# A change to a kernel

A Trainium2 kernel in Tile for eight cores. Each change is traced through the code before it is run; then its result is given, and at the end why.

## The inputs

From the reference program:

~~~python
D_MODEL = 1024
BATCH = 1
SEQ = 512
DEPTH = 2
GRID_W = 64
CTX_LEN = 256
N_MIXERS = 2
N_MLA = (DEPTH + 1) // 2
N_HYENA = DEPTH // 2
MLA_HEADS = 16
QK_NOPE = 64
QK_ROPE = 32
QK_DIM = QK_NOPE + QK_ROPE
V_HEAD = 64
Q_LORA = 512
KV_LORA = 256
ROPE_THETA = 10000.0
Q_BLOCK = 128
HY_BANDS = 16
HY_POS_DIM = 1 + 2 * HY_BANDS
HY_FILTER_HIDDEN = 64
HY_DECAY_SLOW = math.log(100.0) / 1.5
HY_DECAY_FAST = math.log(100.0) / 0.3
HY_FILTER_INIT = 0.02
D_FF = 2816
EPS = 1e-6
F32 = jnp.float32
kernel_name = 'hybrid_mla_hyena_prefix_dit'
~~~

The reference program's inputs, by name, type and shape, before any split over the cores:

~~~text
x: bfloat16 [1, 512, 1024]
c: bfloat16 [1, 1024]
ctx: bfloat16 [1, 256, 1024]
c_ctx: bfloat16 [1024]
mod_w: bfloat16 [2, 1024, 6144]
mod_b: bfloat16 [2, 6144]
norm_mix_g: bfloat16 [2, 1024]
norm_ffn_g: bfloat16 [2, 1024]
mla_w_dq: bfloat16 [1, 1024, 512]
mla_g_q: bfloat16 [1, 512]
mla_w_uq: bfloat16 [1, 512, 1536]
mla_w_dkv: bfloat16 [1, 1024, 288]
mla_g_kv: bfloat16 [1, 256]
mla_w_uk: bfloat16 [1, 256, 1024]
mla_w_uv: bfloat16 [1, 256, 1024]
mla_w_o: bfloat16 [1, 1024, 1024]
hy_w_in: bfloat16 [1, 1024, 3072]
hy_b_in: bfloat16 [1, 3072]
hy_conv_w: bfloat16 [1, 3, 3072]
hy_conv_b: bfloat16 [1, 3072]
hy_f_w1: bfloat16 [1, 33, 64]
hy_f_b1: bfloat16 [1, 64]
hy_f_freq1: bfloat16 [1, 64]
hy_f_w2: bfloat16 [1, 64, 64]
hy_f_b2: bfloat16 [1, 64]
hy_f_freq2: bfloat16 [1, 64]
hy_f_w3: bfloat16 [1, 64, 2048]
hy_decay: bfloat16 [1, 1024]
hy_d_bias: bfloat16 [1, 1024]
hy_w_out: bfloat16 [1, 1024, 1024]
hy_b_out: bfloat16 [1, 1024]
ffn_w_up: bfloat16 [2, 1024, 5632]
ffn_conv_w: bfloat16 [2, 3, 5632]
ffn_conv_b: bfloat16 [2, 5632]
ffn_w_down: bfloat16 [2, 2816, 1024]
final_g: bfloat16 [1024]
~~~

## The kernel

This version passes the check below. Parts that the changes do not touch are left out, as marked.

~~~python
import math
import ml_dtypes
import numpy as np
import concourse.bass as bass
from concourse import mybir
BF = mybir.dt.bfloat16
HF = mybir.dt.float16
F32 = mybir.dt.float32
I32 = mybir.dt.int32
ACT = mybir.ActivationFunctionType
ALU = mybir.AluOpType
AX = mybir.AxisListType
GROUP = [list(range(8))]
RANKS = ("core_a", "core_b", "hbm")
L = 512
# ... lines 16 to 36 left out
def _rope_table(copies, scale=1.0):
# ... lines 38 to 52 left out
def kernel(tc, ins, outs):
    nc = tc.nc
    pid = nc.partition_id()
    V, S, T, G, D = nc.vector, nc.scalar, nc.tensor, nc.gpsimd, nc.sync
# ... lines 57 to 65 left out
    zf_d = nc.inline_tensor(np.concatenate([zhi, _bf(zfeat - zhi.astype(np.float32))], axis=0), name="zf_d")
    tv_d = nc.inline_tensor(_f32(-tvec.reshape(4, 128).T), name="tv_d")
    id_d = nc.inline_tensor(_bf(np.eye(128)), name="id_d")
    import contextlib
    with contextlib.ExitStack() as st:
        wp = st.enter_context(tc.sbuf_pool(name="wp", bufs=1))
        wk = st.enter_context(tc.sbuf_pool(name="wk", bufs=1))
# ... lines 73 to 76 left out
        def sb(shape, dt, name, tag=None, bufs=None, pool=None):
            return (pool or wk).tile(list(shape), dt, name=name, tag=tag or name, bufs=bufs)
        def pt(shape, name, dt=F32, tag="b", bufs=None):
            bufs = bufs or cur["b"]
            return cur["p"].tile(list(shape), dt, name=name, tag=tag, bufs=bufs)
        def gate(load, after):
            tc.add_manual_dep(load.ins, after.ins.name,
                              mybir.DependencyInfo(mybir.DependencyClass.Sync, mybir.DependencyReason.DATA),
                              reason="load phase")
        cT = sb([128, 2], BF, "cT", pool=wp)
        D.dma_start(out=cT[:, 0:1], in_=ins["c"][0].rearrange("(p k) -> p k", k=1))
        D.dma_start(out=cT[:, 1:2], in_=ins["c_ctx"][:].rearrange("(p k) -> p k", k=1))
        modw = ins["mod_w"]
        mwa = sb([128, 2048], BF, "mwa", pool=wp)
        D.dma_start(out=mwa[:], in_=modw[0, :, 0:2048])
        epst = sb([128, 1], F32, "epst")
# ... lines 93 to 95 left out
        xc = sb([96, 1024], BF, "xc", pool=wp)
        S.dma_start(out=xc[0:64, :], in_=ins["x"][0])
        S.dma_start(out=xc[64:96, :], in_=ins["ctx"][0])
        ident = sb([128, 128], BF, "ident", pool=wp)
        G.dma_start(out=ident[:], in_=id_d[:])
        rows2 = sb([118, 128], BF, "rows2", pool=wp)
        G.dma_start(out=rows2[0:96, :], in_=ins["mod_b"][:, :].rearrange("d (m p) -> (d m) p", p=128))
        G.dma_start(out=rows2[96:112, :], in_=ins["norm_mix_g"][:, :].rearrange("d (m p) -> (d m) p", p=128))
        G.dma_start(out=rows2[112:116, :], in_=ins["mla_g_q"][0].rearrange("(m p) -> m p", p=128))
        G.dma_start(out=rows2[116:118, :], in_=ins["mla_g_kv"][0].rearrange("(m p) -> m p", p=128))
        identh = sb([128, 128], HF, "identh", pool=wp)
        rows4 = sb([32, 128], BF, "rows4", pool=wp)
        wdkv = sb([128, 8, 288], BF, "wdkv", pool=wp)
# ... lines 109 to 111 left out
        wuk = sb([128, 2, 128], BF, "wuk", pool=wp)
# ... lines 113 to 116 left out
        def loads_latent(after):
            def ld(o, i, q=D):
                gate(q.dma_start(out=o, in_=i), after)
            ld(wdq[:, 0:4, :], ins["mla_w_dq"][0].rearrange("(k p) n -> p k n", p=128)[:, 0:4, :])
            ld(wdq[:, 4:8, :], ins["mla_w_dq"][0].rearrange("(k p) n -> p k n", p=128)[:, 4:8, :])
            ld(ropek[64:128, :], rope_d[:, bass.ds(pid * 64, 64)])
            ld(wuk[:], ins["mla_w_uk"][0].rearrange("(k p) n -> p k n", p=128))
# ... lines 124 to 129 stand in the diff
        V.memset(rows1[:], 0.0)
        wup = [sb([128, 8, 2 * FF], BF, f"wup{l}", pool=wp) for l in range(2)]
        wdn = [sb([128, 3, 1024], BF, f"wdn{l}", pool=wp) for l in range(2)]
        tv = sb([128, 4], F32, "tv", pool=wp)
        decb = sb([128, 128], BF, "decb", pool=wp)
        win = sb([128, 8, 3, 128], BF, "win", pool=wp)
        wout = sb([128, 8, 1024], BF, "wout", pool=wp)
        fw1b = sb([66, 64], BF, "fw1b", pool=wp)
        fcol = sb([64, 4], BF, "fcol", pool=wp)
        zf = sb([66, L], BF, "zf", pool=wp)
        fw2b = sb([64, 64], BF, "fw2b", pool=wp)
        fw3b = sb([64, 2, 128], BF, "fw3b", pool=wp)
        def load_ffn(l, after):
            src = ins["ffn_w_up"][l].rearrange("(k p) n -> p k n", p=128)
            for hh in range(2):
                for ag in range(2):
                    gate(D.dma_start(out=wup[l][:, 4 * hh:4 * hh + 4, FF * ag:FF * ag + FF],
                                     in_=src[:, 4 * hh:4 * hh + 4, bass.ds(pid * FF + 2816 * ag, FF)]), after)
            gate(D.dma_start(out=wdn[l][:, 0:2, :], in_=ins["ffn_w_down"][l, 0:256].rearrange("(k p) n -> p k n", p=128)), after)
            gate(D.dma_start(out=wdn[l][0:96, 2, :], in_=ins["ffn_w_down"][l, 256:352]), after)
# ... lines 150 to 172 stand in the diff
            cw, cb = ins["ffn_conv_w"], ins["ffn_conv_b"]
            for ag in range(2):
                base = pid * FF + ag * 2816
                ld(rows1[12 * ag:12 * ag + 12, :], cw[:, :, bass.ds(base, 256)].rearrange("l t (j p) -> l t j p", p=128))
                ld(rows1[24 + 6 * ag:30 + 6 * ag, 0:96], cw[:, :, bass.ds(base + 256, 96)])
                ld(rows1[36 + 4 * ag:40 + 4 * ag, :], cb[:, bass.ds(base, 256)].rearrange("l (j p) -> l j p", p=128))
                ld(rows1[44 + 2 * ag:46 + 2 * ag, 0:96], cb[:, bass.ds(base + 256, 96)])
            ld(rows1[48:57, :], ins["hy_conv_w"][0].rearrange("t (g c) -> t g c", g=3)[:, :, bass.ds(pid * 128, 128)])
# ... lines 181 to 195 stand in the diff
            tlk = [sb([128, 4, L], BF, f"tlk{i}", pool=wp, tag=("mwa", "wdkv")[i]) for i in range(2)]
            for i in range(2):
                ld(tlk[i][:], cs_lk[i].rearrange("(k p) n -> p k n", p=128))
            for g in range(3):
                ld(win[:, :, g, :], ins["hy_w_in"][0].rearrange("(k p) n -> p k n", p=128)[:, :, bass.ds(pid * 128 + 1024 * g, 128)])
            tkl_t = sb([128, 2, 4, L], BF, "tkl", pool=wp, tag="wdq")
# ... lines 202 to 212 stand in the diff
        V.memset(ones[:], 1.0)
        onesm = sb([128, 128], BF, "onesm", pool=wp)
        V.memset(onesm[:], 1.0 / 1024.0)
        def preload(func, ap):
            S.activation(warm[:, 0:1], ap, func, scale=0.0, bias=1.0)
# ... lines 218 to 223 left out
        def bc_tok(v, k, t):
            return v.unsqueeze(1).to_broadcast([128, k, t])
# ... lines 226 to 233 left out
        def open_cc(outs_, n_):
            ctx = tc.collective(replica_groups=GROUP, shared_outs=outs_, sems=n_)
            return ctx, ctx.__enter__()
        def send(cc, i, dst, src, **pat):
            inc = cc.remote_dma_broadcast_einops(dst, src, remote_sem=cc.sems[i], **pat)
            cc.wait_inc(cc.sems[i], inc, acquire=[dst])
        kT = [sb([97, 768], HF, f"kT{h}") for h in range(2)]
        va = sb([128, 6, 2, 65], HF, "va")
        pkv = sb([128, 3, 96], HF, "pkv")
        wkpe = sb([128, 8, 128], BF, "wkpe", pool=wp)
        V.memset(wkpe[:, :, 0:64], 0.0)
        V.memset(pkv[:, 2, :], 0.0)
        for h in range(2):
            V.memset(kT[h][96:97, :], 1.0)
        V.memset(va[:, :, :, 64:65], 1.0)
# ... lines 249 to 255 stand in the diff
        for k in range(8):
            mm = T.transpose(xtp[:, k, :], xc[:, 128 * k:128 * k + 128], ident[0:96, 0:96])
            if k == 0:
                loads_dkv(mm)
        sq = sb([128, 8, 96], BF, "sq")
        S.activation(sq[:], xtp[:], ACT.Square, scale=1.0 / 32.0)
        preload(ACT.Sqrt, sq[0:1, 0, 0:1])
        def modmm(w, ntile, nc_, name):
            p = pt([128, ntile, nc_], name + "p", tag="m", bufs=1)
            for m in range(ntile):
                T.matmul(p[:, m, :], lhsT=w[:, 128 * m:128 * m + 128], rhs=sc[:, 0:nc_], start=True, stop=True)
            o = sb([128, ntile * nc_], F32, name)
            cp = V.tensor_copy(o[:], p[:].rearrange("p m c -> p (m c)"))
            return o, cp
        def mod_sum(g, n_, name):
            o = sb([128, n_], F32, name)
            V.tensor_reduce(o[:], g[:].rearrange("p r n -> p n r"), axis=AX.X, op=ALU.add)
            return o
        ma, cp = modmm(mwa, 16, 2, "ma")
# ... lines 275 to 279 left out
        xT = sb([128, 8, 96], F32, "xT")
        V.tensor_copy(xT[:], xtp[:])
        r0 = rsqrt(ssp[:], 128, 96, "r0")
        v2 = transpose_rows(rows2, 118, "v2", S)
        gmix = [v2[:, 96 + 8 * l:104 + 8 * l] for l in range(2)]
        gq = v2[:, 112:116]
        gkv = v2[:, 116:118]
# ... lines 287 to 292 stand in the diff
        V.tensor_tensor(A0[:], mga[:, 8:16, :], bc_feat(gb1[:], 8, 2), ALU.add)
# ... lines 294 to 305 stand in the diff
            for a in range(2):
                G.tensor_scalar(d[:, :, a, 0, :], s[:, :, a, 1, :], -1.0, None, ALU.mult)
                G.tensor_copy(d[:, :, a, 1, :], s[:, :, a, 0, :])
# ... lines 309 to 317 stand in the diff
        for m in range(2):
            S.activation(sqkv[:, m, :], kvp[m][:], ACT.Square, scale=1.0 / 16.0)
        skv = pt([128, 96], "skv", tag="m", bufs=1)
# ... lines 321 to 324 left out
        V.tensor_tensor(tk1[64:96, :], kvp[2][64:96, 0:64], ropek[64:96, :], ALU.mult)
        V.tensor_tensor(tk2[64:96, :], kvp[2][96:128, 0:64], ropek[96:128, :], ALU.mult)
        rkv = rsqrt(skv[:], 128, 96, "rkv")
# ... lines 328 to 334 stand in the diff
            for k in range(8):
                T.matmul(cqp[:, m, :], lhsT=wdq[:, k, 128 * m:128 * m + 128], rhs=hT[:, k, 0:64],
                         start=k == 0, stop=k == 7)
        sqq = sb([128, 4, 64], BF, "sqq")
        S.activation(sqq[:], cqp[:], ACT.Square, scale=1.0 / math.sqrt(512.0))
        sqp = pt([128, 64], "sqp", tag="m", bufs=1)
        for m in range(4):
            T.matmul(sqp[:], lhsT=ones[:], rhs=sqq[:, m, :], start=m == 0, stop=m == 3)
        rq = rsqrt(sqp[:], 128, 64, "rq")
        preload(ACT.Exp, sqq[0:1, 0, 0:1])
        pq = sb([128, 4, 64], HF, "pq")
# ... lines 346 to 352 stand in the diff
            G.tensor_copy(wq[:, :, 0, 64 * h:64 * h + 64], wuq[:, :, 96 * h:96 * h + 64])
            G.tensor_copy(wq[:, :, 1, 32 * h:32 * h + 32], wuq[:, :, 96 * h + 64:96 * h + 96])
            rot_cols(wq[:, :, 1, 64 + 32 * h:96 + 32 * h], wuq[:, :, 96 * h + 64:96 * h + 96])
        knp = pt([128, 2, 512], "knp", tag="w", bufs=2)
        for m in range(2):
            T.matmul(knp[:, 0, :], lhsT=wuk[:, m, :], rhs=kvall[:, m, 0:512], start=m == 0, stop=m == 1)
# ... lines 359 to 370 left out
        qT = [sb([97, L], HF, f"qT{h}", tag="t1", bufs=5) for h in range(2)]
# ... lines 372 to 374 left out
        for m in range(4):
            T.matmul(qn[:], lhsT=wq[:, m, 0, :], rhs=qall[:, :, m, :], start=m == 0, stop=m == 3)
        t1 = sb([64, L], HF, "tq1", tag="t1", bufs=5)
        t2 = sb([64, L], HF, "tq2", tag="t1", bufs=5)
        V.tensor_tensor(t1[:], qpe[0:64, :], rope[0:64, :], ALU.mult)
        V.tensor_tensor(t2[:], qpe[64:128, :], rope[64:128, :], ALU.mult)
        for h in range(2):
# ... lines 382 to 393 stand in the diff
        def score(h, qt):
            sp = pt([128, 2, 512], f"sp{h}{qt}", tag="w", bufs=2)
            lq = qT[h][0:96, 128 * qt:128 * qt + 128]
            T.matmul(sp[:, 0, :], lhsT=lq, rhs=kT[h][0:96, 0:512], start=True, stop=True)
            T.matmul(sp[:, 1, 0:256], lhsT=lq, rhs=kT[h][0:96, 512:768], start=True, stop=True)
            V.tensor_reduce(nm[:, h, qt:qt + 1], sp[:].rearrange("p a b -> p (a b)")[:, 0:768], axis=AX.X,
                            op=ALU.max, negate=True)
        def maxrow(h, qt):
            if qt == 0:
# ... lines 403 to 409 stand in the diff
            stp = pt([128, L], f"st{h}{j}")
            T.matmul(stp[:], lhsT=kT[h][:, 128 * j:128 * j + 128], rhs=qT[h][:], start=True, stop=True)
            S.activation(pT[h][:, j, :], stp[:], ACT.Exp)
        def values(h):
            op = pt([128, 4, 65], f"op{h}", tag="m", bufs=1)
            for qt in range(4):
                for j in range(6):
                    T.matmul(op[:, qt, :], lhsT=pT[h][:, j, 128 * qt:128 * qt + 128], rhs=va[:, j, h, :], start=j == 0, stop=j == 5)
# ... lines 418 to 433 stand in the diff
        score(1, 2)
        probs(0, 2)
        score(1, 3)
        for j in range(3, 6):
            probs(0, j)
        for qt in range(4):
            maxrow(1, qt)
        probs(1, 0)
        probs(1, 1)
        probs(1, 2)
# ... lines 444 to 449 stand in the diff
        fwin = sb([128, 4, 128], F32, "fwin")
        for lt in range(4):
            S.activation(fwin[:, lt, :], dab[:], ACT.Exp, scale=tv[:, lt:lt + 1])
        otp = pt([128, L], "otp", HF)
        for qt in range(4):
# ... lines 455 to 461 stand in the diff
        gffn = [v4[:, 8 * l:8 + 8 * l] for l in range(2)]
        gfin = v4[:, 16:24]
        bout = v4[:, 24:32]
        mod0 = sb([128, 48], F32, "mod0")
        V.tensor_tensor(mod0[:, 16:48], mod_sum(mgb8, 32, "mgbs")[:], v2[:, 16:48], ALU.add)
        tapA = v1[:, 0:24].rearrange("p (a l t j) -> p a l t j", a=2, l=2, t=3)
# ... lines 468 to 476 left out
        s3h = sb([128, 3], F32, "s3h")
# ... lines 478 to 483 left out
        def make_A(mod, base, g, name):
            A = sb([128, 8], F32, name)
            V.scalar_tensor_tensor(A[:], mod[:, base:base + 8], 1.0, g, ALU.add, ALU.mult)
            return A
        def shift_vec(mod, base, name):
            o = sb([128, 8], HF, name)
            V.tensor_copy(o[:], mod[:, base:base + 8])
            return o
        def residual_norm(produce, xin, gate_, A, cc, s0, halls, rall, name):
            xo = sb([128, 8, 64], F32, name, tag="xres", bufs=2)
            sp = pt([128, 64], name + "sp", tag="m", bufs=1)
            sqs = []
            def stat(c):
                for mm in range(2):
                    T.matmul(sp[:], lhsT=onesm[:], rhs=sqs[c][:, mm, :], start=c == 0 and mm == 0, stop=c == 3 and mm == 1)
            for c in range(4):
                p = produce(c)
                if c:
                    stat(c - 1)
                xa = sb([128, 2, 64], HF, f"{name}a{c}", tag="xa", bufs=4)
                for mm in range(2):
                    m = 2 * c + mm
                    V.scalar_tensor_tensor(xo[:, m, :], p[:, mm, :], gate_[:, m:m + 1], xin[:, m, :], ALU.mult, ALU.add)
                    S.mul(xa[:, mm, :], xo[:, m, :], A[:, m:m + 1])
                s2 = sb([128, 2, 64], BF, f"{name}q{c}", tag="nsq", bufs=2)
                V.tensor_tensor(s2[:], xo[:, 2 * c:2 * c + 2, :], xo[:, 2 * c:2 * c + 2, :], ALU.mult)
                sqs.append(s2)
                send(cc, s0 + c, halls[c][:], xa[:], repeat="R p m t -> S p R m t")
            stat(3)
            r = rsqrt(sp[:], 128, 64, name + "r")
            send(cc, s0 + 4, rall[:], r[:, 0:64], repeat="R p t -> S p R t")
            return xo
        def out_proj(src, w, name):
            def produce(c):
                p = pt([128, 2, 64], f"{name}p{c}")
                for mm in range(2):
                    m = 2 * c + mm
                    for k in range(8):
                        T.matmul(p[:, mm, :], lhsT=w[:, k, 128 * m:128 * m + 128], rhs=src[:, k, :], start=k == 0, stop=k == 7)
# ... lines 523 to 548 stand in the diff
                        T.matmul(bwp[0:c1_ - c0, ag, j:j + 1], lhsT=wup[l][:, k, FF * ag + c0:FF * ag + c1_], rhs=Bv[:, k:k + 1],
                                 start=k == 0, stop=k == 7)
            nbw, bb = sb([128, 2, 3], F32, f"nbw{l}"), sb([128, 2, 3], F32, f"bb{l}")
            for (n, j0, j1), bias in (((128, 0, 2), biasA[:, :, l, :]), ((96, 2, 3), biasB[0:96, :, l:l + 1])):
                V.tensor_scalar(nbw[0:n, :, j0:j1], bwp[0:n, :, j0:j1], -1.0, None, ALU.mult)
# ... lines 554 to 562 stand in the diff
            for i, (j, ag) in enumerate(tiles):
                w[i] = [v1[0:n[i], c:c + 1] for c in ([12 * ag + 6 * l + 2 * t + j for t in range(3)] if j < 2
                                                       else [24 + 6 * ag + 3 * l + t for t in range(3)])]
            def up(i, k0, k1):
                j, ag = tiles[i]
                c0, c1_ = mts[j]
                if i not in ps:
                    ps[i] = pt([128, L], f"up{l}{i}")
                for k in range(k0, k1):
# ... lines 572 to 587 stand in the diff
                z[i] = s_
            def mult_(j):
                nn = n[2 * j]
                V.tensor_tensor(act[0:nn, j, :], z[2 * j][0:nn, :], z[2 * j + 1][0:nn, :], ALU.mult)
# ... lines 592 to 597 stand in the diff
            mm = up(0, 4, 8)
# ... lines 599 to 631 stand in the diff
                    dn[m] = pt([128, L], f"dn{l}{m}")
                for j in jj:
                    nn = mts[j][1] - mts[j][0]
# ... lines 635 to 645 left out
            def produce(c):
# ... lines 647 to 652 left out
        mod1 = sb([128, 48], F32, "mod1")
# ... lines 654 to 659 left out
        side = {}
        def sin_a(i, lhsT, rhs):
# ... lines 662 to 666 left out
            G.tensor_scalar(r[:], t[:], MAGIC, MAGIC, ALU.add, ALU.subtract)
            G.tensor_tensor(t[:], t[:], r[:], ALU.subtract)
            side["t"] = t
        def sin_b(i):
# ... lines 671 to 711 stand in the diff
                    for lt in range(4):
# ... lines 713 to 718 stand in the diff
        def next_cc0(rcv):
            hs, ra = norm_bufs("n2")
            ctx, cc = open_cc([rcv[:]] + [x[:] for x in hs] + [ra[:]], 9)
# ... lines 722 to 741 stand in the diff
        def hin(g, k0, k1):
            if g not in hz:
                hz[g] = pt([128, L], f"hz{g}")
# ... lines 745 to 774 stand in the diff
        gb = sb([128, 8], F32, "gbout")
        G.tensor_tensor(gb[:], mod1[:, 16:24], bout, ALU.mult)
        xb = sb([128, 8, 64], F32, "xb", tag="xT")
        G.tensor_tensor(xb[:], x2[:], bc_feat(gb[:], 8, 64), ALU.add)
        yp = pt([128, L], "yp")
        Y = sb([128, 2, 4, 128], HF, "Y", tag="wkpe", pool=wp)
        for half in range(2):
# ... lines 782 to 794 left out
            V.tensor_tensor(pr[0][:], Vs[0][:], Hr, ALU.mult)
            V.tensor_tensor(pr[3][:], Vs[0][:], Hi, ALU.mult)
            V.tensor_tensor(pr[1][:], Vs[1][:], Hi, ALU.mult)
# ... lines 798 to 803 stand in the diff
                    T.matmul(yp[:], lhsT=Y[:, a, kt, :], rhs=late["tkl"][a][:, kt, :], start=half == 0 and a == 0 and kt == 0,
                             stop=half == 1 and a == 1 and kt == 3)
        yb = sb([128, L], HF, "yb", tag="t1", bufs=5)
        V.scalar_tensor_tensor(yb[:], vv[:], v1[:, 63:64], yp[:], ALU.mult, ALU.add)
        yo = sb([128, L], HF, "yo", tag="t1", bufs=5)
# ... lines 809 to 821 stand in the diff
        fp = pt([64, 1024], "fp", HF)
        sqs, xgs = [], []
        def fin_pe(c):
# ... lines 825 to 828 left out
        for c in range(4):
# ... lines 830 to 833 left out
            for mm in range(2):
                m = 2 * c + mm
                V.scalar_tensor_tensor(x4[:, m, :], p[:, mm, :], gate2[:, m:m + 1], x3[:, m, :], ALU.mult, ALU.add)
                S.mul(xg[:, mm, :], x4[:, m, :], gfin[:, m:m + 1])
            s2 = sb([128, 2, 64], BF, f"fq{c}", tag="nsq", bufs=2)
            V.tensor_tensor(s2[:], x4[:, 2 * c:2 * c + 2, :], x4[:, 2 * c:2 * c + 2, :], ALU.mult)
            sqs.append(s2)
# ... lines 841 to 852 stand in the diff
~~~

## The check

Each version is built for the chip and then run in the instruction-level simulator with its race detector on. The run must end, and the outputs must be finite and agree with the reference within bounds. A version can fail by a data race, a semaphore race, a deadlock, NaN or inf, wrong values, a read of memory that it has not written, or a refusal by the build. The simulator fills memory that was never written with NaN and refuses most reads of bytes that still belong to an earlier tile. Tile gives a tile its slot at its first write; tiles of one tag take their slots in the order in which the code first writes them, while other ready work may be reordered; a deadlock over slots is found when the kernel is built.

## Change 1, to the kernel above

~~~diff
--- before.py
+++ after.py
@@ -124,6 +124,9 @@
             ld(wuv[:], ins["mla_w_uv"][0].rearrange("(k p) n -> p k n", p=128))
             ld(wuq[:], ins["mla_w_uq"][0].rearrange("(k p) n -> p k n", p=128))
             ld(rope[:], ropeq_d[:])
+            ld(mwb[:, 0:2048], modw[0, :, 2048:4096])
+        def loads_mwb(after):
+            gate(D.dma_start(out=mwb[:, 2048:4096], in_=modw[0, :, 4096:6144]), after)
         mwb = sb([128, 4096], BF, "mwb", pool=wp)
         wo = sb([128, 8, 1024], BF, "wo", pool=wp)
         rows1 = sb([64, 128], BF, "rows1", pool=wp)
@@ -150,23 +153,12 @@
         def loads_attention(after):
             def ld(o, i):
                 gate(D.dma_start(out=o, in_=i), after)
-            ld(decb[:], ins["hy_decay"][0:1, :].to_broadcast([128, 128]))
-            ld(tv[:], tv_d[:])
-            for hh in range(2):
-                ld(mwb[:, 2048 * hh:2048 * hh + 2048], modw[0, :, 2048 + 2048 * hh:4096 + 2048 * hh])
-            for o, i in ((fcol[:, 0:1], "hy_f_b1"), (fcol[:, 1:2], "hy_f_freq1"), (fcol[:, 2:3], "hy_f_b2"), (fcol[:, 3:4], "hy_f_freq2")):
-                ld(o, ins[i][0].rearrange("(p k) -> p k", k=1))
-            ld(zf[:], zf_d[:])
-            ld(fw1b[0:33, :], ins["hy_f_w1"][0])
-            ld(fw1b[33:66, :], ins["hy_f_w1"][0])
-            ld(fw2b[:], ins["hy_f_w2"][0])
-            ld(fw3b[:], ins["hy_f_w3"][0].rearrange("h (a n) -> h a n", a=2)[:, :, bass.ds(pid * 128, 128)])
-        def loads_ffn0w(after):
-            def ld(o, i):
-                gate(D.dma_start(out=o, in_=i), after)
             for hh in range(4):
                 ld(wo[:, 2 * hh:2 * hh + 2, :],
                    ins["mla_w_o"][0].rearrange("(k p) n -> p k n", p=128)[:, 2 * hh:2 * hh + 2, :])
+            load_ffn(0, after)
+            ld(decb[:], ins["hy_decay"][0:1, :].to_broadcast([128, 128]))
+            ld(tv[:], tv_d[:])
             ld(rows4[0:16, :], ins["norm_ffn_g"][:, :].rearrange("d (m p) -> (d m) p", p=128))
             ld(rows4[16:24, :], ins["final_g"][:].rearrange("(m p) -> m p", p=128))
             ld(rows4[24:32, :], ins["hy_b_out"][0].rearrange("(m p) -> m p", p=128))
@@ -181,15 +173,19 @@
             ld(rows1[57:60, :], ins["hy_b_in"][0].rearrange("(g c) -> g c", g=3)[:, bass.ds(pid * 128, 128)])
             ld(rows1[60:63, :], ins["hy_conv_b"][0].rearrange("(g c) -> g c", g=3)[:, bass.ds(pid * 128, 128)])
             ld(rows1[63:64, :], ins["hy_d_bias"][:, :])
-            load_ffn(0, after)
-        late = {}
-        def loads_ffn0(after):
-            def ld(o, i):
-                gate(D.dma_start(out=o, in_=i), after)
+            for o, i in ((fcol[:, 0:1], "hy_f_b1"), (fcol[:, 1:2], "hy_f_freq1"), (fcol[:, 2:3], "hy_f_b2"), (fcol[:, 3:4], "hy_f_freq2")):
+                ld(o, ins[i][0].rearrange("(p k) -> p k", k=1))
+            ld(zf[:], zf_d[:])
+            ld(fw1b[0:33, :], ins["hy_f_w1"][0])
+            ld(fw1b[33:66, :], ins["hy_f_w1"][0])
+            ld(fw2b[:], ins["hy_f_w2"][0])
+            ld(fw3b[:], ins["hy_f_w3"][0].rearrange("h (a n) -> h a n", a=2)[:, :, bass.ds(pid * 128, 128)])
+        def loads_mod1(after):
             mw1 = sb([128, 6144], BF, "mw1", pool=wp, tag="mwb")
             for hh in range(4):
-                ld(mw1[:, 1536 * hh:1536 * hh + 1536], modw[1, :, 1536 * hh:1536 * hh + 1536])
+                gate(D.dma_start(out=mw1[:, 1536 * hh:1536 * hh + 1536], in_=modw[1, :, 1536 * hh:1536 * hh + 1536]), after)
             late.update(mw1=mw1)
+        late = {}
         def loads_hyena_in(after):
             def ld(o, i):
                 gate(D.dma_start(out=o, in_=i), after)
@@ -202,11 +198,11 @@
             for i in range(2):
                 ld(tkl_t[:, i], cs_kl[i].rearrange("(k p) n -> p k n", p=128))
             late.update(tlk=tlk, tkl=[tkl_t[:, 0], tkl_t[:, 1]])
-        def loads_hyena(after):
+        def loads_hyena(after, after2):
             for hh in range(4):
                 gate(D.dma_start(out=wout[:, 2 * hh:2 * hh + 2, :],
                                  in_=ins["hy_w_out"][0].rearrange("(k p) n -> p k n", p=128)[:, 2 * hh:2 * hh + 2, :]), after)
-            load_ffn(1, after)
+            load_ffn(1, after2)
         def copy_(eng, o, i):
             return eng.copy(o, i) if eng is S else eng.tensor_copy(o, i)
         ones = sb([128, 128], BF, "ones", pool=wp)
@@ -249,7 +245,12 @@
         mga8 = sb([128, 8, 32], F32, "mga8", tag="mg", bufs=1)
         kvall = sb([128, 3, 768], HF, "kvall", tag="pT", bufs=2)
         qall = sb([128, 8, 4, 64], HF, "qall", tag="pT", bufs=2)
-        c1, cc1 = open_cc([mga8[:], kvall[:], qall[:]], 3)
+        halls = [sb([128, 8, 2, 64], HF, f"n1h{c}", tag=("hallA", "hallA2", "hallB", "hallB2")[c]) for c in range(4)]
+        rall = sb([128, 8, 64], F32, "n1r", tag="rall")
+        mgb8 = sb([128, 8, 32], F32, "mgb8")
+        mg18 = sb([128, 8, 48], F32, "mg18")
+        oall = sb([128, 8, 64], HF, "oall")
+        c1, cc1 = open_cc([mga8[:], kvall[:], qall[:]] + [x[:] for x in halls] + [rall[:], mgb8[:], mg18[:], oall[:]], 11)
         sc = sb([128, 2], BF, "sc")
         S.activation(sc[:], cT[:], ACT.Silu)
         xtp = pt([128, 8, 96], "xtp", BF)
@@ -287,6 +288,9 @@
         gb1 = sb([128, 8], F32, "gb1")
         G.tensor_scalar(gb1[:], v2[:, 8:16], 1.0, None, ALU.add)
         G.tensor_copy(identh[:], ident[:])
+        xn = sb([128, 8, 96], F32, "xn", tag="act")
+        V.tensor_tensor(xn[:, 0:4], xT[:, 0:4], bc_tok(r0[:], 4, 96), ALU.mult)
+        G.tensor_tensor(xn[:, 4:8], xT[:, 4:8], bc_tok(r0[:], 4, 96), ALU.mult)
         mga = mod_sum(mga8, 32, "mga").rearrange("p (m c) -> p m c", c=2)
         hT = sb([128, 8, 96], HF, "hT")
         A0 = sb([128, 8, 2], F32, "A0")
@@ -294,12 +298,13 @@
         B0 = sb([128, 8, 2], F32, "B0")
         V.tensor_tensor(B0[:], mga[:, 0:8, :], bc_feat(v2[:, 0:8], 8, 2), ALU.add)
         V.tensor_tensor(A0[:], A0[:], bc_feat(gmix[0], 8, 2), ALU.mult)
-        xn = sb([128, 8, 96], F32, "xn", tag="act")
-        for hh in range(2):
-            V.tensor_tensor(xn[:, 4 * hh:4 * hh + 4], xT[:, 4 * hh:4 * hh + 4], bc_tok(r0[:], 4, 96), ALU.mult)
-            for k in range(4 * hh, 4 * hh + 4):
-                V.tensor_scalar(hT[:, k, 0:64], xn[:, k, 0:64], A0[:, k, 0:1], B0[:, k, 0:1], ALU.mult, ALU.add)
-                S.activation(hT[:, k, 64:96], xn[:, k, 64:96], ACT.Identity, scale=A0[:, k, 1:2], bias=B0[:, k, 1:2])
+        hc = sb([128, 8, 32], F32, "hc")
+        for k in range(4, 8):
+            S.activation(hT[:, k, 0:64], xn[:, k, 0:64], ACT.Identity, scale=A0[:, k, 0:1], bias=B0[:, k, 0:1])
+        V.tensor_tensor(hc[:], xn[:, :, 64:96], A0[:, :, 1:2].to_broadcast([128, 8, 32]), ALU.mult)
+        V.tensor_tensor(hT[:, :, 64:96], hc[:], B0[:, :, 1:2].to_broadcast([128, 8, 32]), ALU.add)
+        for k in range(4):
+            V.tensor_scalar(hT[:, k, 0:64], xn[:, k, 0:64], A0[:, k, 0:1], B0[:, k, 0:1], ALU.mult, ALU.add)
         def rot_cols(dst, src):
             d = dst.rearrange("p k (a b c) -> p k a b c", a=2, b=2)
             s = src.rearrange("p k (a b c) -> p k a b c", a=2, b=2)
@@ -309,9 +314,9 @@
         G.tensor_copy(wkpe[:, :, 64:96], wdkv[:, :, 256:288])
         rot_cols(wkpe[:, :, 96:128], wdkv[:, :, 256:288])
         kvp = [pt([128, 96], f"kvp{m}") for m in range(3)]
-        for k in range(8):
+        for i, k in enumerate((4, 0, 5, 1, 6, 2, 7, 3)):
             for m in range(2):
-                T.matmul(kvp[m][:], lhsT=wdkv[:, k, 128 * m:128 * m + 128], rhs=hT[:, k, :], start=k == 0, stop=k == 7)
+                T.matmul(kvp[m][:], lhsT=wdkv[:, k, 128 * m:128 * m + 128], rhs=hT[:, k, :], start=i == 0, stop=i == 7)
         for k in range(8):
             T.matmul(kvp[2][:], lhsT=wkpe[:, k, :], rhs=hT[:, k, :], start=k == 0, stop=k == 7)
         sqkv = sb([128, 2, 96], BF, "sqkv")
@@ -328,7 +333,8 @@
         S.copy(pkv[64:96, 2, 64:96], kvp[2][64:96, 64:96])
         V.tensor_tensor(pkv[64:96, 2, 0:64], tk1[64:96, :], tk2[64:96, :], ALU.add)
         for m in range(2):
-            V.scalar_tensor_tensor(pkv[:, m, :], kvp[m][:], gkv[:, m:m + 1], rkv[:], ALU.mult, ALU.mult)
+            lk = V.scalar_tensor_tensor(pkv[:, m, :], kvp[m][:], gkv[:, m:m + 1], rkv[:], ALU.mult, ALU.mult)
+        loads_mwb(lk)
         send(cc1, 1, kvall[:], pkv[:], repeat="R p m t -> S p m (R t)")
         cqp = pt([128, 4, 64], "cqp", tag="w", bufs=2)
         for m in range(4):
@@ -346,7 +352,6 @@
         for m in range(4):
             lq = V.scalar_tensor_tensor(pq[:, m, :], cqp[:, m, :], gq[:, m:m + 1], rq[:], ALU.mult, ALU.mult)
         send(cc1, 2, qall[:], pq[:], repeat="R p m t -> S p R m t")
-        c1.__exit__(None, None, None)
         loads_attention(lq)
         wq = sb([128, 4, 2, 128], BF, "wq", pool=wp)
         for h in range(2):
@@ -382,12 +387,6 @@
             S.mul(qT[h][0:64, :], qn[64 * h:64 * h + 64, :], SCALE)
             V.tensor_tensor(qT[h][64:96, :], t1[32 * h:32 * h + 32, :], t2[32 * h:32 * h + 32, :], ALU.add)
         S.copy(va[:, :, :, 0:64], vpf[:, 0:768].rearrange("p (j h d) -> p j h d", j=6, h=2))
-        halls = [sb([128, 8, 2, 64], HF, f"n1h{c}", tag=("hallA", "hallA2", "hallB", "hallB2")[c]) for c in range(4)]
-        rall = sb([128, 8, 64], F32, "n1r", tag="rall")
-        mgb8 = sb([128, 8, 32], F32, "mgb8", tag="mg", bufs=1)
-        mg18 = sb([128, 8, 48], F32, "mg18")
-        oall = sb([128, 8, 64], HF, "oall")
-        c2, cc2 = open_cc([x[:] for x in halls] + [rall[:], mgb8[:], mg18[:], oall[:]], 8)
         nm = sb([128, 2, 4], HF, "nm")
         oq = sb([128, 4, 128], HF, "oq", tag="t1", bufs=5)
         mrow, pT, opp = {}, {}, {}
@@ -403,7 +402,7 @@
                 mrow[h] = pt([1, L], f"mrow{h}", tag="m", bufs=1)
             T.matmul(mrow[h][:, 128 * qt:128 * qt + 128], lhsT=nm[:, h, qt:qt + 1], rhs=identh[:], start=True, stop=True)
             if qt == 3:
-                S.copy(qT[h][96:97, :], mrow[h][:])
+                copy_(V if h else S, qT[h][96:97, :], mrow[h][:])
         def probs(h, j):
             if j == 0:
                 pT[h] = sb([128, 6, L], HF, f"pT{h}", tag="pT", bufs=2)
@@ -418,16 +417,11 @@
             rc = sb([128, 4], F32, f"rc{h}")
             V.reciprocal(rc[:], op[:, :, 64])
             V.tensor_tensor(oq[:, :, 64 * h:64 * h + 64], op[:, :, 0:64], bc_feat(rc[:], 4, 64), ALU.mult)
-        score(0, 0)
-        score(0, 1)
-        mb0, cp = modmm(mwb, 32, 1, "mb0")
-        loads_ffn0w(cp)
-        send(cc2, 0, mgb8[:], mb0[:], repeat="R p c -> S p R c")
-        score(0, 2)
-        score(0, 3)
+        for qt in range(4):
+            score(0, qt)
+        score(1, 0)
         for qt in range(4):
             maxrow(0, qt)
-        score(1, 0)
         score(1, 1)
         probs(0, 0)
         probs(0, 1)
@@ -444,6 +438,9 @@
         values(0)
         for j in range(3, 6):
             probs(1, j)
+        mb0, cp = modmm(mwb, 32, 1, "mb0")
+        loads_mod1(cp)
+        send(cc1, 3, mgb8[:], mb0[:], repeat="R p c -> S p R c")
         values(1)
         dab = sb([128, 128], F32, "dab")
         S.activation(dab[:], decb[:], ACT.Abs)
@@ -455,7 +452,7 @@
             T.transpose(otp[:, 128 * qt:128 * qt + 128], oq[:, qt, :], identh[:])
         oT = sb([128, L], HF, "oT", tag="t1", bufs=5)
         V.tensor_copy(oT[:], otp[:])
-        send(cc2, 1, oall[:], oT[:], rearrange="R p (S t) -> S p R t")
+        send(cc1, 4, oall[:], oT[:], rearrange="R p (S t) -> S p R t")
         preload(ACT.Sqrt, fwin[0:1, 3, 0:1])
         v1 = transpose_rows(rows1, 64, "v1", V)
         v4 = transpose_rows(rows4, 32, "v4", V)
@@ -523,26 +520,27 @@
                 return p
             return produce
         mts = ((0, 128), (128, 256), (256, 352))
-        def conv_zr(p, n, rall, nbw, zr):
+        def conv_pad(zr, n, nbw):
             G.tensor_copy(zr[0:n, 0:L + 2:L + 1], nbw.to_broadcast([n, 2]))
+        def conv_zr(p, n, rall, zr):
             V.tensor_tensor(zr[0:n, 1:L + 1], p[0:n, :], rall[0:n].rearrange("p r t -> p (r t)"), ALU.mult)
-        def conv_y0(zr, n, w, b, name):
-            y = sb([128, L], F32, name, tag="t2", bufs=4)
+        def conv_y0(zr, n, w, b, name, two):
+            y = sb([128, L], HF if two else F32, name, tag="th" if two else "t2", bufs=2)
             S.activation(y[0:n, :], zr[0:n, 1:L + 1], ACT.Identity, bias=b, scale=w[1])
-            return y
-        def tap(eng, src, w, y, n, o):
-            if eng is V:
-                V.scalar_tensor_tensor(o[0:n, :], src, w, y[0:n, :], ALU.mult, ALU.add)
-                return
-            t = sb([128, L], HF, "taptmp", tag="taptmp", bufs=2)
-            S.mul(t[0:n, :], src, w)
-            G.tensor_tensor(o[0:n, :], t[0:n, :], y[0:n, :], ALU.add)
-        def conv_y1(eng, zr, y, n, w):
-            tap(eng, zr[0:n, 0:L], w[0], y, n, y)
-        def conv_y2(eng, zr, y, n, w, o):
-            tap(eng, zr[0:n, 2:L + 2], w[2], y, n, o)
+            if not two:
+                return y, None
+            t = sb([128, L], HF, name + "t", tag="taptmp", bufs=2)
+            S.mul(t[0:n, :], zr[0:n, 0:L], w[0])
+            return y, t
+        def conv_y1(zr, y, t, n, w):
+            if t is None:
+                V.scalar_tensor_tensor(y[0:n, :], zr[0:n, 0:L], w[0], y[0:n, :], ALU.mult, ALU.add)
+            else:
+                V.tensor_tensor(y[0:n, :], y[0:n, :], t[0:n, :], ALU.add)
+        def conv_y2(zr, y, n, w, o):
+            V.scalar_tensor_tensor(o[0:n, :], zr[0:n, 2:L + 2], w[2], y[0:n, :], ALU.mult, ALU.add)
         def ffn_bias(l, Bv):
-            bwp = pt([128, 2, 3], f"bw{l}", tag="m", bufs=1)
+            bwp = pt([128, 2, 3], f"bw{l}")
             for j, (c0, c1_) in enumerate(mts):
                 for ag in range(2):
                     for k in range(8):
@@ -554,9 +552,9 @@
                 V.tensor_tensor(bb[0:n, :, j0:j1], bwp[0:n, :, j0:j1], s3[0:n, l, :, j0:j1], ALU.mult)
                 V.tensor_tensor(bb[0:n, :, j0:j1], bb[0:n, :, j0:j1], bias, ALU.add)
             return nbw, bb
-        def ffn(l, halls, rall, Bv, hooks, next_cc):
+        def ffn(l, halls, rall, bias, hooks, next_cc):
             act = sb([128, 3, L], HF, f"act{l}", tag="act", bufs=1)
-            nbw, bb = ffn_bias(l, Bv)
+            nbw, bb = bias
             tiles = [(j, ag) for j in range(3) for ag in (1, 0)]
             ps, zr, y, z, w = {}, {}, {}, {}, {}
             n = [mts[j][1] - mts[j][0] for j, _ in tiles]
@@ -572,16 +570,19 @@
                     mm = T.matmul(ps[i][0:n[i], :], lhsT=wup[l][:, k, FF * ag + c0:FF * ag + c1_],
                                   rhs=halls[k // 2][:, :, k % 2, :], start=k == 0, stop=k == 7)
                 return mm
+            def pad_(i):
+                j, ag = tiles[i]
+                zr[i] = sb([128, L + 2], HF, f"zr{l}{i}", tag="zr", bufs=4)
+                conv_pad(zr[i], n[i], nbw[0:n[i], ag, j:j + 1])
             def zr_(i):
                 j, ag = tiles[i]
-                zr[i] = sb([128, L + 2], HF, f"zr{l}{i}", tag="zr", bufs=4)
-                conv_zr(ps[i], n[i], rall, nbw[0:n[i], ag, j:j + 1], zr[i])
-                y[i] = conv_y0(zr[i], n[i], w[i], bb[0:n[i], ag, j:j + 1], f"y{l}{i}")
-            def y1_(i, eng):
-                conv_y1(eng, zr[i], y[i], n[i], w[i])
-            def y2_(i):
+                conv_zr(ps[i], n[i], rall, zr[i])
+                y[i], z[i] = conv_y0(zr[i], n[i], w[i], bb[0:n[i], ag, j:j + 1], f"y{l}{i}", not ag)
+                hook(("act", i))
+            def taps(i):
+                conv_y1(zr[i], y[i], z[i], n[i], w[i])
                 z[i] = y[i] if tiles[i][1] else sb([128, L], HF, f"za{l}{i}", tag="za", bufs=3)
-                conv_y2(V, zr[i], y[i], n[i], w[i], z[i])
+                conv_y2(zr[i], y[i], n[i], w[i], z[i])
             def silu_(i):
                 s_ = sb([128, L], HF, f"sg{l}{i}", tag="sg", bufs=2)
                 S.activation(s_[0:n[i], :], z[i][0:n[i], :], ACT.Silu)
@@ -592,6 +593,8 @@
             def hook(i):
                 if i in hooks:
                     hooks[i]()
+            for i in range(4):
+                pad_(i)
             hook("start")
             up(0, 0, 4)
             up(1, 0, 4)
@@ -599,33 +602,31 @@
             if "loads" in hooks:
                 hooks["loads"](mm)
             zr_(0)
-            y1_(0, V)
-            y2_(0)
+            taps(0)
+            silu_(0)
             up(1, 4, 8)
             zr_(1)
-            silu_(0)
-            y1_(1, G)
-            hook("a")
             for j in (1, 2):
                 g, a = 2 * j, 2 * j + 1
                 up(g, 0, 8)
                 zr_(g)
-                y2_(a - 2)
+                taps(a - 2)
                 mult_(j - 1)
-                y1_(g, V)
-                y2_(g)
+                if j == 1:
+                    pad_(4)
+                    pad_(5)
+                taps(g)
+                silu_(g)
                 hook(("b", j))
                 up(a, 0, 8)
                 zr_(a)
-                silu_(g)
                 hook(("c", j))
-                y1_(a, G if j < 2 else V)
-            y2_(5)
+            taps(5)
             mult_(2)
-            hook("end")
             rcv = sb([128, 4, 8, 2, 64], HF, f"rcv{l}", tag="pT", bufs=2)
             rsb = sb([128, 4, 8, 2, 64], HF, f"rsb{l}", tag="pT", bufs=2)
             c3, cc3, extra = next_cc(rcv)
+            hook("end")
             dn = {}
             def down(m, jj):
                 if m not in dn:
@@ -671,41 +672,46 @@
             o = sb([64, L], HF, f"fo{i}", tag="t1", bufs=5)
             S.activation(o[:], side["t"][:], ACT.Sin, scale=2.0 * math.pi * (1.0 - 2.0 ** -22))
             side["h"] = o
+        def mod1_send():
+            mb1, _ = modmm(late["mw1"], 48, 1, "mb1")
+            send(cc1, 10, mg18[:], mb1[:], repeat="R p c -> S p R c")
+            c1.__exit__(None, None, None)
         def ffn0_start():
             preload(ACT.Silu, epst[0:1, :])
+            V.tensor_tensor(mod1[:], mod_sum(mg18, 48, "mg1s")[:], v2[:, 48:96], ALU.add)
+            side["A3"] = make_A(mod1, 8, gmix[1], "A3")
+            side["A4"] = make_A(mod1, 32, gffn[1], "A4")
+            side["B3"] = shift_vec(mod1, 0, "B3")
+            side["B4"] = shift_vec(mod1, 24, "B4")
             sin_a(0, fw1b[:], zf[:])
-        def ffn0_a():
+        def ffn0_s0():
             sin_b(0)
+        def ffn0_b1():
             sin_a(1, fw2b[:], side["h"][:])
-        def ffn0_b1():
+        def ffn0_c1():
             sin_b(1)
-        def filt(a):
+        def filt_mm(a):
             f3p = pt([128, 4, 128], f"f3p{a}", tag="m", bufs=1)
             for lt in range(4):
                 T.matmul(f3p[:, lt, :], lhsT=side["h"][:, 128 * lt:128 * lt + 128], rhs=fw3b[:, a, :], start=True, stop=True)
+            side["f3p"] = f3p
+        def filt_ev(a):
             f = sb([128, 4, 128], F32, f"flt{a}", tag=("va", "hT")[a])
-            S.copy(f[:], f3p[:])
+            S.copy(f[:], side["f3p"][:])
             G.tensor_tensor(f[:], f[:], fwin[:], ALU.mult)
             side[f"f{a}"] = f
-        def ffn0_c1():
-            filt(0)
         def ffn0_b2():
-            filt(1)
-            mb1, cp = modmm(late["mw1"], 48, 1, "mb1")
-            loads_hyena_in(cp)
-            send(cc2, 7, mg18[:], mb1[:], repeat="R p c -> S p R c")
-            c2.__exit__(None, None, None)
+            filt_mm(0)
+            filt_ev(0)
+        def ffn0_c2():
+            filt_mm(1)
+            filt_ev(1)
         def ffn0_end():
             f0, f1 = side["f0"], side["f1"]
             G.memset(f1[0:1, 0, :], 0.0)
             G.tensor_tensor(fpq[:, 0], f0[:], f1[:], ALU.add)
             G.tensor_tensor(fpq[:, 1], f1[:], f0[:], ALU.subtract)
         def ffn0_exchange():
-            V.tensor_tensor(mod1[:], mod_sum(mg18, 48, "mg1s")[:], v2[:, 48:96], ALU.add)
-            side["A3"] = make_A(mod1, 8, gmix[1], "A3")
-            side["A4"] = make_A(mod1, 32, gffn[1], "A4")
-            side["B3"] = shift_vec(mod1, 0, "B3")
-            side["B4"] = shift_vec(mod1, 24, "B4")
             for a in range(2):
                 hp = pt([128, 4, 128], f"hp{a}", tag="m", bufs=1)
                 for kt in range(4):
@@ -713,6 +719,16 @@
                         T.matmul(hp[:, kt, :], lhsT=late["tlk"][a][:, lt, 128 * kt:128 * kt + 128], rhs=fpq[:, a, lt, :],
                                  start=lt == 0, stop=lt == 3)
                 S.copy(H[:, a], hp[:])
+        def hyena_bias():
+            bwp = pt([128, 3], "bwh")
+            for g in range(3):
+                for k in range(8):
+                    T.matmul(bwp[:, g:g + 1], lhsT=win[:, k, g, :], rhs=side["B3"][:, k:k + 1], start=k == 0, stop=k == 7)
+            nbw, bb = sb([128, 3], F32, "nbwh"), sb([128, 3], F32, "bbh")
+            V.scalar_tensor_tensor(nbw[:], bwp[:], -1.0, v1[:, 57:60], ALU.mult, ALU.subtract)
+            V.tensor_tensor(bb[:], nbw[:], s3h[:], ALU.mult)
+            V.tensor_tensor(bb[:], v1[:, 60:63], bb[:], ALU.subtract)
+            return nbw, bb
         def norm_bufs(name):
             hs = [sb([128, 8, 2, 64], HF, f"{name}h{c}", tag=("hallA", "hallA2", "hallB", "hallB2")[c]) for c in range(4)]
             return hs, sb([128, 8, 64], F32, name + "r", tag="rall")
@@ -722,20 +738,16 @@
             return ctx, cc, (hs, ra)
         A2 = make_A(mod0, 32, gffn[0], "A2")
         B2 = shift_vec(mod0, 24, "B2")
-        x1 = residual_norm(out_proj(oall, wo, "x1"), xT[:, :, 0:64], mod0[:, 16:24], A2, cc2, 2, halls, rall, "x1")
-        produce, c3, cc3, (halls, rall) = ffn(0, halls, rall, B2, {
-            "start": ffn0_start, "loads": loads_ffn0, "a": ffn0_a, ("b", 1): ffn0_b1, ("c", 1): ffn0_c1,
-            ("b", 2): ffn0_b2, "end": ffn0_end, "exchange": ffn0_exchange}, next_cc0)
+        bias0 = ffn_bias(0, B2)
+        mod1_send()
+        x1 = residual_norm(out_proj(oall, wo, "x1"), xT[:, :, 0:64], mod0[:, 16:24], A2, cc1, 5, halls, rall, "x1")
+        produce, c3, cc3, (halls, rall) = ffn(0, halls, rall, bias0, {
+            "start": ffn0_start, "loads": loads_hyena_in, ("act", 0): ffn0_s0, ("b", 1): ffn0_b1, ("c", 1): ffn0_c1,
+            ("b", 2): ffn0_b2, ("c", 2): ffn0_c2, "end": ffn0_end, "exchange": ffn0_exchange}, next_cc0)
+        bwh = hyena_bias()
         x2 = residual_norm(produce, x1, mod0[:, 40:48], side["A3"], cc3, 4, halls, rall, "x2")
         c3.__exit__(None, None, None)
-        bwp = pt([128, 3], "bwh", tag="m", bufs=1)
-        for g in range(3):
-            for k in range(8):
-                T.matmul(bwp[:, g:g + 1], lhsT=win[:, k, g, :], rhs=side["B3"][:, k:k + 1], start=k == 0, stop=k == 7)
-        nbw, bb = sb([128, 3], F32, "nbwh"), sb([128, 3], F32, "bbh")
-        V.scalar_tensor_tensor(nbw[:], bwp[:], -1.0, v1[:, 57:60], ALU.mult, ALU.subtract)
-        V.tensor_tensor(bb[:], nbw[:], s3h[:], ALU.mult)
-        V.tensor_tensor(bb[:], v1[:, 60:63], bb[:], ALU.subtract)
+        nbw, bb = bwh
         hz, hw = {}, {}
         for g in range(3):
             hw[g] = [v1[:, 48 + 3 * t + g:49 + 3 * t + g] for t in range(3)]
@@ -745,30 +757,35 @@
             for k in range(k0, k1):
                 mm = T.matmul(hz[g][:], lhsT=win[:, k, g, :], rhs=halls[k // 2][:, :, k % 2, :], start=k == 0, stop=k == 7)
             return mm
-        def hconv(g, e1, e2):
-            zr = sb([128, L + 2], HF, f"hzr{g}", tag="zr", bufs=4)
-            conv_zr(hz[g], 128, rall, nbw[:, g:g + 1], zr)
-            y = conv_y0(zr, 128, hw[g], bb[:, g:g + 1], f"hy{g}")
-            conv_y1(e1, zr, y, 128, hw[g])
+        hzr = [sb([128, L + 2], HF, f"hzr{g}", tag="zr", bufs=4) for g in range(3)]
+        for g in (2, 1, 0):
+            conv_pad(hzr[g], 128, nbw[:, g:g + 1])
+        hy, ht, hzz = {}, {}, {}
+        def hzr_(g, two):
+            conv_zr(hz[g], 128, rall, hzr[g])
+            hy[g], ht[g] = conv_y0(hzr[g], 128, hw[g], bb[:, g:g + 1], f"hy{g}", two)
+        def htaps(g):
+            conv_y1(hzr[g], hy[g], ht[g], 128, hw[g])
             z = sb([128, L], HF, f"hzz{g}", tag="za", bufs=3)
-            conv_y2(e2, zr, y, 128, hw[g], z)
+            conv_y2(hzr[g], hy[g], 128, hw[g], z)
             return z
         hin(2, 0, 4)
-        hin(1, 0, 4)
-        loads_hyena(hin(2, 4, 8))
-        z2 = hconv(2, V, V)
-        hin(1, 4, 8)
-        z1 = hconv(1, V, V)
-        hin(0, 0, 8)
+        m1 = hin(2, 4, 8)
+        hin(1, 0, 8)
+        m2 = hin(0, 0, 8)
+        loads_hyena(m1, m2)
+        hzr_(2, False)
+        hzr_(1, True)
+        z2 = htaps(2)
+        z1 = htaps(1)
         vv = sb([128, L], HF, "vv", tag="t1", bufs=5)
         V.tensor_tensor(vv[:], z2[:], z1[:], ALU.mult)
-        z0 = hconv(0, G, G)
         vtp = pt([128, L], "vtp", HF)
         for lt in range(4):
             T.transpose(vtp[:, 128 * lt:128 * lt + 128], vv[:, 128 * lt:128 * lt + 128], identh[:])
         vT = sb([128, 4, 128], HF, "vT", tag="t1", bufs=5)
-        for hh in range(2):
-            copy_(S if hh == 0 else V, vT[:, 2 * hh:2 * hh + 2, :], vtp[:, 256 * hh:256 * hh + 256].rearrange("p (a b) -> p a b", a=2))
+        conv_zr(hz[0], 128, rall, hzr[0])
+        S.copy(vT[:], vtp[:].rearrange("p (a b) -> p a b", a=4))
         yall = sb([128, 8, 64], HF, "yall", tag="oall")
         halls3, rall3 = norm_bufs("n3")
         c4, cc4 = open_cc([yall[:]] + [x[:] for x in halls3] + [rall3[:]], 6)
@@ -798,6 +815,8 @@
             V.tensor_tensor(Y[:, 0, k0:k0 + 2, :], pr[0][:], pr[1][:], ALU.add)
             V.tensor_tensor(pr[2][:], Vs[1][:], Hr, ALU.mult)
             V.tensor_tensor(Y[:, 1, k0:k0 + 2, :], pr[2][:], pr[3][:], ALU.subtract)
+        hy[0], ht[0] = conv_y0(hzr[0], 128, hw[0], bb[:, 0:1], "hy0", True)
+        z0 = htaps(0)
         for half in range(2):
             for a in range(2):
                 for kt in range(2 * half, 2 * half + 2):
@@ -809,13 +828,14 @@
         V.tensor_tensor(yo[:], yb[:], z0[:], ALU.mult)
         send(cc4, 0, yall[:], yo[:], rearrange="R p (S t) -> S p R t")
         preload(ACT.Sqrt, Y[0:1, 0, 0, 0:1])
+        bias1 = ffn_bias(1, side["B4"])
         x3 = residual_norm(out_proj(yall, wout, "x3"), xb, mod1[:, 16:24], side["A4"], cc4, 1, halls3, rall3, "x3")
         c4.__exit__(None, None, None)
         fallt = sb([64, 2, 8, 512], BF, "fallt", tag="wo", pool=wp)
         def next_cc1(rcv):
             ctx, cc = open_cc([rcv[:], fallt[:]], 6)
             return ctx, cc, None
-        produce, c5, cc5, _ = ffn(1, halls3, rall3, side["B4"], {"start": lambda: preload(ACT.Silu, epst[0:1, :])}, next_cc1)
+        produce, c5, cc5, _ = ffn(1, halls3, rall3, bias1, {"start": lambda: preload(ACT.Silu, epst[0:1, :])}, next_cc1)
         gate2 = mod1[:, 40:48]
         x4 = sb([128, 8, 64], F32, "x4", tag="xres", bufs=2)
         stp = pt([64, 1], "fst", tag="m", bufs=1)
@@ -841,12 +861,12 @@
             xgs.append(xg)
         fin_pe(3)
         rf = rsqrt(stp[:], 64, 1, "rf")
-        fo = sb([64, 2, 512], BF, "fo", tag="xc", pool=wp)
+        fo = [sb([64, 512], BF, f"fo{i}", tag=("xc", "wuk")[i], pool=wp) for i in range(2)]
         ov = out[0].rearrange("(r t) (h f) -> h t r f", r=8, h=2)
-        S.mul(fo[:, 0, :], fp[:, 0:512], rf[0:64, 0:1])
-        V.tensor_scalar(fo[:, 1, :], fp[:, 512:1024], rf[0:64, 0:1], None, ALU.mult)
+        S.mul(fo[0][:], fp[:, 0:512], rf[0:64, 0:1])
+        V.tensor_scalar(fo[1][:], fp[:, 512:1024], rf[0:64, 0:1], None, ALU.mult)
         for i in range(2):
-            send(cc5, 4 + i, fallt[:, i], fo[:, i, :], repeat="R p f -> S p R f")
+            send(cc5, 4 + i, fallt[:, i], fo[i][:], repeat="R p f -> S p R f")
         c5.__exit__(None, None, None)
         D.dma_start(out=ov[0], in_=fallt[:, 0])
         S.dma_start(out=ov[1], in_=fallt[:, 1])
~~~

### Trace

1. The diff, in order:
 - `loads_latent` gains the first `mwb` half and a new `loads_mwb` takes the second.
 - `loads_attention` takes wo, FFN 0 and the small rows; `loads_mod1` writes `mw1` (tag "mwb"); `loads_hyena` has two gates.
 - `c1` opens with mga8, kvall, qall, four halls, rall, mgb8, mg18 and oall, 11 semaphores; `mgb8` leaves tag "mg".
 - `xn` moves up; `hc` is new; the hT writes are split; the kvp order becomes 4,0,5,1,6,2,7,3.
 - `c1.__exit__` leaves the place after send 2; `c2` goes.
 - The score order, one mrow copy and the mb0 send (index 3) change; the oall send becomes 4.
 - Conv helpers split into pad, zr and taps (tags zr, th, t2, taptmp); `bwp` moves to PSUM tag "b".
 - `mod1_send` sends index 10 and exits `c1`; FFN and hyena hooks are rearranged; x1 sends through `cc1` from 5.
 - `fo` becomes two tiles, tags xc and wuk.

2. Loads. Does any read of mwb precede its write? `ld(mwb[:, 0:2048], ...)` and `loads_mwb(lk)` are both traced before `modmm(mwb, 32, 1, "mb0")`. The name `mwb` is bound before the functions run. `mw1` takes the mwb slot and is first written after mb0's matmuls in code order; `gate(..., cp)` is behind them too. `late.update(mw1=mw1)` runs before `late["mw1"]` is read in `mod1_send`. `late = {}` executes at definition time, before any call. This closes.

3. hT. Columns 0:64 of k 4..7 come from `S.activation`, of k 0..3 from `V.tensor_scalar`; columns 64:96 of every k from the V add over `hc`. All 8 × 96 columns are written. The xn halves 0:4 (V) and 4:8 (G) use SBUF only, so GpSimd touches no PSUM. With i = 0 at k = 4 and i = 7 at k = 3, each kvp bank starts once and stops once. `kvp[2]` keeps its own order. The values are unchanged.

4. Attention and PSUM tag "m" (one slot). First writes run mrow0, mrow1, op0, mb0p, op1 in code order. Each earlier tile is read before the next is written: mrow by the copy at qt 3, op0 by its normalise, mb0p by `V.tensor_copy`. No cycle shows. `copy_(V if h else S, ...)` writes partition 96 from PSUM, legal on either engine.

5. FFN slots. pad_(0..3) fill four zr slots. At j = 1: zr_(2), taps(1), mult_(0), then pad_(4) and pad_(5). zr0 and zr1 have had their last reads in taps(0) and taps(1), so the two slots free. At j = 2: zr_(4), taps(3), mult_(1), taps(4), zr_(5), then taps(5). y tiles alternate t2 and th, two slots each; y4 needs y0, already read by silu_(0). `z[1]` holds the tap temporary until `taps(1)` passes it on and replaces it. `conv_y1` adds y and t in fp16, which is only rounding. This holds together.

6. Side work. `("act", 0)` runs sin_b(0) after sin_a(0) from "start". ("b",1) reads `side["h"]`; ("c",1) finishes it; filters at ("b",2) and ("c",2) set f0 and f1 before "end". `tlk` is in `late` from the "loads" hook, before "exchange". `hyena_bias` reads B3, set in `ffn0_start`. All are produced first.

7. Hyena. hzr pads for 2, 1, 0 come before the zr writes. `hz[0]` is read by `conv_zr` after the vT transposes; z0 is made before `yo` reads it. `fo[1]` needs 1024 bytes per partition where wuk had 512, so its slot grows to the larger.

8. Collectives, indices. On cc1: 0 mga8, 1 kvall, 2 qall, 3 mgb8, 4 oall, 5 to 8 halls (s0 + c), 9 rall (s0 + 4), 10 mg18. Eleven indices match `open_cc(..., 11)`, none used twice. The count closes.

9. Collectives, lifetime. When does `c1` end against its last send? The calls run `bias0 = ffn_bias(0, B2)`, `mod1_send()`, then `residual_norm(..., cc1, 5, halls, rall, "x1")`. `mod1_send` ends with `c1.__exit__(None, None, None)`. So the five sends on `cc1.sems[5]` to `cc1.sems[9]`, with their `wait_inc`, are issued after the context has closed. In the version before, x1 used cc2 and `c2.__exit__` stood in `ffn0_b2`, later than x1. c3, c4 and c5 too exit after their last send. The closed context no longer owns those semaphores. `next_cc0` opens another collective with 9 semaphores during FFN 0, so increments of two collectives can fall on the same ones. This one does not close.

10. Tag "pT". kvall and qall are shared outputs of the still open c1 and hold both pT slots; `pT[0]` and `pT[1]` are first written by probs, before the exit. If the exit counts as an access of shared outputs, pT[0] waits for the exit, which follows send 4, which depends on pT[0]: a cycle. The printed lines do not show such an access: kvall and qall are acquired through `wait_inc`. It stays possible.

11. Weighing. Steps 2 to 8 close. Step 9 is in the code on every schedule: five sends and waits on semaphores of a closed collective. Step 10 depends on what the exit touches, and a builder check on use after exit would show as a refusal. The forecast is a failure, most likely as a semaphore race on indices 5 to 9.

Verdict before the run: it fails with a semaphore race (chance of passing: 34 in 100).

### Result

The version passed the check.

## Why change 1 passed

A near version was refused by the build:

~~~text
ValueError: Not enough space for pool "wk" with 94.03125 kb per partition, max_allocated=0 in MemoryType.SB. There was 92.25 kb per partition left
Pool allocated at kernel.py:92
~~~

From that version to this one:

~~~diff
--- before.py
+++ after.py
@@ -526,5 +526,5 @@
             V.tensor_tensor(zr[0:n, 1:L + 1], p[0:n, :], rall[0:n].rearrange("p r t -> p (r t)"), ALU.mult)
         def conv_y0(zr, n, w, b, name, two):
-            y = sb([128, L], HF if two else F32, name, tag="th" if two else "t2", bufs=2 if two else 4)
+            y = sb([128, L], HF if two else F32, name, tag="th" if two else "t2", bufs=2)
             S.activation(y[0:n, :], zr[0:n, 1:L + 1], ACT.Identity, bias=b, scale=w[1])
             if not two:
~~~

Space in pool `wk` is what the build refused in the near version. It asked for 94.03125 KiB per partition where 92.25 was left. The only differing line sets `bufs=2` in `conv_y0`, where the near version gave tag "t2" four slots. A `[128, L]` F32 tile takes 2048 bytes per partition, so two fewer save 4 KiB: 90.03125 KiB, 2.21875 under the limit.

The printed declarations agree. In `wk` the change adds 1024 bytes for `mgb8` outside tag "mg", 1024 for `hc` and 2 × 1024 for the new tag "th". It takes 2 × 2048 from "t2", a net of zero. In `wp`, `fo[1]` raises the slot of "wuk" from 512 to 1024 bytes.

Two slots suffice. In the printed code the gate tiles of each FFN (`ag` 1, indices 0, 2, 4) and the hyena's `hy2` take F32 slots; within an FFN `y[4]` needs the slot of `y[0]`. `taps(0)` and `silu_(0)` read that before `zr_(4)` writes, so no slot cycle arises.

The deciding rule, that all slots of a pool must fit, comes from the message. The sends on `cc1` after `c1.__exit__` did pass; which builder property permits them is not shown.

On a chip. No chip run of this version is shown, and a pass in the simulator leaves that open.

The trace in hindsight. Step 9 went wrong. It took `c1.__exit__(None, None, None)` in `mod1_send` to end ownership of the semaphores, so that `residual_norm(..., cc1, 5, halls, rall, "x1")` would share counts with the collective of `next_cc0`. No printed line says that exit frees them. `cc.wait_inc` only declares a coming count, and this core's later accesses to the acquired buffers wait for it; announced counts are all waited for by the kernel's end. So the printed code supported a question, not a finding, and the run reported no race. Step 11 rested its forecast on step 9 and was wrong with it.

Step 10 raised an exit access that no line shows, and the build found no cycle.

Step 5 counted the two "t2" and two "th" slots and their reuse correctly, but no step added their bytes. The sum of `mgb8`, `hc`, "th" and "t2" would have shown that `wk` does not grow. Step 3's "values are unchanged" is too strong: the kvp summation order changes, which affects rounding only.

To carry over. When a change adds tiles or tags to a nearly full pool, add up bytes times slots for every tag changed, then check that the reduced slot count is still released in time. Do not treat the exit of a collective context as a release of its semaphores unless the code or a rule says so.
